# A change to a kernel

A Trainium2 kernel in Tile. Each change is traced through the code before it is run; then its result is given, and at the end why.

## The inputs

From the reference program:

~~~python
D_MODEL = 1024
BATCH = 1
SEQ = 1024
DEPTH = 2
GRID_W = 64
CTX_LEN = 256
HEAD_DIM = 64
A_HEADS = 8
A_KV_HEADS = 2
A_GROUP = A_HEADS // A_KV_HEADS
B_HEADS = 8
NA_ROWS = 8
NA_COLS = 16
Q_BLOCK = 128
ROPE_THETA = 10000.0
MLA_HEADS = 16
MLA_Q_LORA = 768
MLA_KV_LORA = 256
MLA_NOPE_DIM = 64
MLA_ROPE_DIM = 32
MLA_V_DIM = 64
D_FF = 2816
CONV_WIDTH = 3
N_MOD = 6
EPS = 1e-6
DEEPNORM_ALPHA = (2 * DEPTH) ** 0.25
DEEPNORM_BETA = (8 * DEPTH) ** -0.25
HEAD_SCALE = HEAD_DIM ** -0.5
MLA_SCALE = (MLA_NOPE_DIM + MLA_ROPE_DIM) ** -0.5
_A_Q = A_HEADS * HEAD_DIM
_A_KV = A_KV_HEADS * HEAD_DIM
_B_W = B_HEADS * HEAD_DIM
EVEN_IN_DIM = _A_Q + 2 * _A_KV + 3 * _B_W
EVEN_SPLITS = (_A_Q, _A_Q + _A_KV, _A_Q + 2 * _A_KV, _A_Q + 2 * _A_KV + _B_W, _A_Q + 2 * _A_KV + 2 * _B_W)
EVEN_OUT_DIM = (A_HEADS + B_HEADS) * HEAD_DIM
ODD_IN_DIM = MLA_Q_LORA + MLA_KV_LORA + MLA_ROPE_DIM
ODD_OUT_DIM = MLA_HEADS * MLA_V_DIM
kernel_name = 'hybrid_gqa_natten_mla_convglu_dit'
~~~

The reference program's inputs, by name, type and shape:

~~~text
x: float32 [1, 1024, 1024]
c: float32 [1, 1024]
ctx: float32 [1, 256, 1024]
c_ctx: float32 [1024]
l0_w_ada: float32 [1024, 6144]
l0_b_ada: float32 [6144]
l0_w_in: float32 [1024, 2304]
l0_q_gain: float32 [64]
l0_k_gain: float32 [64]
l0_rpb: float32 [8, 15, 31]
l0_w_out: float32 [1024, 1024]
l0_ln1_g: float32 [1024]
l0_ln1_b: float32 [1024]
l0_w_up: float32 [1024, 5632]
l0_conv_w: float32 [3, 2816]
l0_conv_b: float32 [2816]
l0_w_down: float32 [2816, 1024]
l0_ln2_g: float32 [1024]
l0_ln2_b: float32 [1024]
l1_w_ada: float32 [1024, 6144]
l1_b_ada: float32 [6144]
l1_w_in: float32 [1024, 1056]
l1_cq_gain: float32 [768]
l1_ckv_gain: float32 [256]
l1_w_uq: float32 [768, 1536]
l1_w_ukv: float32 [256, 2048]
l1_w_out: float32 [1024, 1024]
l1_ln1_g: float32 [1024]
l1_ln1_b: float32 [1024]
l1_w_up: float32 [1024, 5632]
l1_conv_w: float32 [3, 2816]
l1_conv_b: float32 [2816]
l1_w_down: float32 [2816, 1024]
l1_ln2_g: float32 [1024]
l1_ln2_b: float32 [1024]
~~~

## The kernel

This version passes the check below. Parts that the changes do not touch are left out, as marked.

~~~python
import heapq
import itertools
from contextlib import ExitStack
import concourse.bass as bass
import concourse.tile as tile
from concourse import mybir
from concourse.masks import make_identity
from concourse._compat import with_exitstack
F32 = mybir.dt.float32
F32R = mybir.dt.float32r
AF = mybir.ActivationFunctionType
ALU = mybir.AluOpType
AX = mybir.AxisListType
PSUM = bass.MemoryType.PSUM
DRAM = bass.MemoryType.DRAM
P = 128
D = 1024
KB = D // P
NX = 1024
NCTX = 256
NT = NX + NCTX
NTT = NT // P
# ... lines 23 to 26 left out
HEAD_SCALE = 0.125
# ... lines 28 to 30 left out
WINDOWS = (0, 8, 24, 32)
GQA_SCHED = {
    "period": 6.9, "sb": (-2.298, -2.26), "sa": (-1.989, -1.955), "m0": -1.631, "mx": -2.127, "mc": -1.747,
# ... lines 34 to 37 left out
NAT_SCHED = {
    "period": 4.1, "sb": (-2.129, -2.002), "sa": (-1.77, -1.658), "m0": -1.478, "mx": -1.975, "mc": -1.644,
# ... lines 40 to 43 left out
MLA_SCHED = {
    "period": 7.6, "sb": (-2.003, -1.947), "sa": (-1.783, -1.62), "m0": -1.211, "mx": -1.85, "mc": -1.583,
# ... lines 46 to 48 left out
def attention(tc, pa, pp, ident, mone, units, engines=("tensor", "scalar", "vector")):
# ... lines 50 to 54 left out
    def region(tag, sched):
# ... lines 56 to 62 left out
        return psum[:, 0 : sched["wide"]] if tag == "sa" else psum[:, 1536:2560]
    def plan_context(i, u, sched):
# ... lines 65 to 67 left out
        st = pa.tile([P, 3, 4], F32, name=f"st_{name}", tag="stc", bufs=2)
        scores, probs, tps, parts, avs = {}, {}, {}, {}, {}
        def score(h):
            ps = scores[h] = region("t", sched)
            passes = u["context"][h]["passes"]
            for j in range(2):
                for pi, (q, k) in enumerate(passes):
                    nc.tensor.matmul(
                        ps[:, j * 256 : j * 256 + 256], q[:, NX + j * P : NX + j * P + P], k[:, NX:NT],
                        start=pi == 0, stop=pi == len(passes) - 1,
                    )
        def maximum(h):
            nc.vector.reduce_max(
                st[:, 0, 2 * h : 2 * h + 2], scores[h].rearrange("p (j k) -> p j k", k=256), axis=AX.X, negate=True
            )
        def exponential(h):
            pt = probs[h] = pa.tile([P, 512], F32, name=f"p_{name}_{h}", tag="pc", bufs=2)
            for j in range(2):
                c = 2 * h + j
                nc.scalar.activation(
                    pt[:, j * 256 : j * 256 + 256], scores[h][:, j * 256 : j * 256 + 256], AF.Exp,
                    bias=st[:, 0, c : c + 1], scale=1.0, accum_out=st[:, 1, c : c + 1],
                )
            nc.gpsimd.tensor_tensor(
                st[:, 2, 2 * h : 2 * h + 2], st[:, 1, 2 * h : 2 * h + 2], mone[:, 0:2], ALU.pow
            )
            for j in range(2):
                x = pt[:, j * 256 : j * 256 + 256]
                nc.gpsimd.tensor_scalar(x, x, st[:, 2, 2 * h + j : 2 * h + j + 1], 0.0, op0=ALU.mult, op1=ALU.add)
        def transpose(h):
            tp = tps[h] = region("t", sched)
            for kt in range(2):
                for j in range(2):
                    o, c = (2 * kt + j) * P, j * 256 + kt * P
                    nc.tensor.transpose(tp[:, o : o + P], probs[h][:, c : c + P], ident)
            ph = pa.tile([P, 512], F32R, name=f"ph_{name}_{h}", tag="ph", bufs=5)
            pl = pa.tile([P, 512], F32R, name=f"pl_{name}_{h}", tag="pl", bufs=5)
            parts[h] = (ph, pl)
            nc.scalar.copy(ph, tp)
        def low(h):
            nc.vector.tensor_tensor(parts[h][1], tps[h], parts[h][0].bitcast(F32), ALU.subtract)
        def weighted(h):
            avs[h] = region("av", sched)
            for kt in range(2):
                for part, m in enumerate(parts[h]):
                    nc.tensor.matmul(
                        avs[h], u["context"][h]["v"][:, u["context"][h]["vc"] + kt, :],
                        m[:, kt * 256 : kt * 256 + 256], start=kt == 0 and part == 0, stop=kt == 1 and part == 1,
                    )
        def finish(h):
            tmp = pa.tile([64, 256], F32, name=f"avt_{name}_{h}", tag="avt", bufs=3)
            nc.scalar.copy(tmp, avs[h][64:128, :])
            nc.vector.tensor_add(u["y"][64 * h : 64 * h + 64, NX:NT], avs[h][0:64, :], tmp)
        for key, f in (("s", score), ("m", maximum), ("e", exponential), ("t", transpose), ("l", low)):
            for h in range(2):
                at(sc[key] + h * sc["d"], lambda f=f, h=h: f(h))
        gap = sched["av"] + 1 - sched["fin"]
        for n, f in enumerate((weighted, finish)):
            for h in range(2):
                at(sched["fin"] - 1 + (n + h + 1) * gap / 4, lambda f=f, h=h: f(h))
    def plan(i, u, sc):
        def at(t, f):
            heapq.heappush(ops, (i + sc["period"] * t, next(serial), f))
        name = u["name"]
        nq = 2
        win, bias = u.get("window", (None, None))
        nown = NTT - 2 if win is None else 16
# ... lines 135 to 174 stand in the diff
            for n, f in enumerate(lst):
                at(t0 + (t1 - t0) * n / len(lst), f)
        def probs(j):
            if pts[j] is None:
                pts[j] = pa.tile([P, NT], F32, name=f"p_{name}_{j}", tag="p", bufs=6)
            return pts[j]
        def source(j, n):
            bank, c0, w = segs[j][n]
            return u["s"][bank][:, c0 : c0 + w], sum(x[2] for x in segs[j][:n]), w
        def maximum(j, n):
            src, _, w = source(j, n)
            if bias is not None:
                nc.vector.tensor_tensor_reduce(
                    probs(j)[:, :w], src, bias[:, 384 * j : 384 * j + 640], -1.0, 3e38, ALU.add, ALU.min,
                    accum_out=st[:, j, 2:3],
                )
            elif len(segs[j]) == 1:
                nc.vector.reduce_max(st[:, j, 2:3], src, axis=AX.X, negate=True)
            else:
                nc.vector.reduce_max(st[:, j, n : n + 1], src, axis=AX.X)
        def both(j):
            nc.vector.tensor_scalar(
                st[:, j, 2:3], st[:, j, 0:1], st[:, j, 1:2], -1.0, op0=ALU.max, op1=ALU.mult
            )
        def exponential(j, n):
            src, o, w = source(j, n)
            pt = probs(j)[:, o : o + w]
            nc.scalar.activation(
                pt, src if bias is None else pt, AF.Exp, bias=st[:, j, 2:3], scale=1.0 if bias is None else -1.0,
                accum_out=st[:, j, 4 + n : 5 + n],
            )
        def normal(j):
            tot = st[:, j, 4:5]
            if len(segs[j]) == 2:
                tot = st[:, j, 6:7]
                nc.gpsimd.tensor_tensor(tot, st[:, j, 4:5], st[:, j, 5:6], ALU.add)
            nc.gpsimd.tensor_tensor(st[:, j, 7:8], tot, mone[:, 0:1], ALU.pow)
            for c in range(0, sum(x[2] for x in segs[j]), 640):
                pt = probs(j)[:, c : c + 640]
                nc.gpsimd.tensor_scalar(pt, pt, st[:, j, 7:8], 0.0, op0=ALU.mult, op1=ALU.add)
        for j in range(nq):
            for n in range(len(segs[j])):
                at(sc["m0" if j == 0 else "mx" if n == 0 else "mc"], lambda j=j, n=n: maximum(j, n))
                at(sc["e0" if j == 0 else "ex" if n == 0 else "ec"], lambda j=j, n=n: exponential(j, n))
            if len(segs[j]) == 2:
                at(max(sc["mx"], sc["mc"]) + 0.001, lambda j=j: both(j))
            at((max(sc["ex"], sc["ec"]) if j else sc["e0"]) + 0.001, lambda j=j: normal(j))
        blocks = {}
        for j in range(nq):
            if win is None:
                own, ctx0 = [(t, t * P) for t in range(8)], NX
            else:
                own = [(4 * win + j + t, 256 * j + t * P) for t in range(3)]
                ctx0 = 0 if j else 384
            for t, c in own + [(nown + t, ctx0 + t * P) for t in range(2)]:
                blocks.setdefault(t, []).append((j, c))
        groups, cur, w = [], [], 0
        for kt in sorted(blocks, key=lambda kt: (-len(blocks[kt]), kt)):
            bw = len(blocks[kt]) * P
            if w + bw > 512:
                groups.append((cur, w))
                cur, w = [], 0
            cur.append((kt, w, blocks[kt]))
            w += bw
        groups.append((cur, w))
# ... lines 240 to 243 left out
        def transpose(g):
# ... lines 245 to 250 left out
            ph = pa.tile([P, 512], F32R, name=f"ph_{nm}", tag="ph", bufs=5)
            pl = pa.tile([P, 512], F32R, name=f"pl_{nm}", tag="pl", bufs=5)
            parts[g] = (ph, pl)
            if g < ngp:
                raw = pa.tile([P, 512], F32, name=f"pr_{nm}", tag="pr", bufs=2)
# ... lines 256 to 266 left out
        def weighted(g):
# ... lines 268 to 270 left out
            for kt, off, bl in grp:
                bw = len(bl) * P
                q0 = bl[0][0] * P
                first = g == order[0] and kt == grp[0][0]
                last = g == order[-1] and kt == grp[-1][0]
                for part, m in enumerate(parts[g]):
                    nc.tensor.matmul(
                        u["av"][:, q0 : q0 + bw], u["v"][:, kt, :], m[:, off : off + bw],
                        start=first and part == 0, stop=last and part == 1, skip_group_check=True,
# ... lines 280 to 285 left out
        def finish():
            tmp = pa.tile([64, 256], F32, name=f"avt_{name}", tag="avt", bufs=3)
# ... lines 288 to 290 left out
            if "parts" in u:
                y = pa.tile([P, 256], F32, name=f"y_{name}", tag="ys", bufs=2)[r0 : r0 + 64]
# ... lines 293 to 299 left out
            dst = u["y"][r0 : r0 + 64, 0:NX]
            if win is None:
                dst = dst[:, u["qt"][0] * P : u["qt"][0] * P + 256]
            else:
                dst = dst.rearrange("p (r c) -> p r c", c=64)[:, :, 16 * win : 16 * win + 16]
                hi, lo = (a.rearrange("p (r c) -> p r c", c=16) for a in (hi, lo))
            nc.vector.tensor_add(dst, hi, lo)
# ... lines 307 to 309 left out
    with tc.manual_schedule(engines={getattr(nc, e).engine for e in engines}):
        early = pa.tile([P, 2], F32, name="early", tag="early", bufs=1)
        nc.scalar.activation(early, mone, AF.Exp)
        nxt, place = 0, 0
        while nxt < len(units) or ops:
            while nxt < len(units):
                sched, make = units[nxt]
                if ops and ops[0][0] < place + sched["period"] * (min(sched["sa"][0], sched["sb"][0]) - 0.01):
# ... lines 318 to 325 left out
def tile_hybrid_block(ctx: ExitStack, tc: tile.TileContext, *aps):
    nc = tc.nc
    A = dict(zip(_INS + _CONSTS, aps[:-1]))
# ... lines 329 to 332 left out
    def split_hi(dst, src, eng):
        if eng == "act":
            nc.scalar.copy(dst, src)
        elif eng == "dve":
            nc.vector.tensor_copy(dst, src)
        else:
            nc.gpsimd.tensor_scalar(dst, src, 1.0, 0.0, op0=ALU.mult, op1=ALU.add)
    def split_lo(dst, src, hi, eng):
        e = nc.vector if eng == "dve" else nc.gpsimd
        e.tensor_tensor(dst, src, hi.bitcast(F32), ALU.subtract)
# ... lines 343 to 349 left out
    dram = ctx.enter_context(tc.tile_pool(name="dram", bufs=1, space=DRAM))
# ... lines 351 to 373 left out
    def mod(l, c, j, m=None):
        a = mods[l][:, c, 8 * j : 8 * j + 8]
        return a if m is None else a[:, m : m + 1]
    def vec(l, name, m=None):
        o = {"g1": 0, "b1": 8, "g2": 16, "b2": 24, "w0": 32, "w1": 54, "w2": 76, "cb": 98}[name]
        n = 8 if o < 32 else 22
        a = vec_l[l][:, o : o + n]
        return a if m is None else a[:, m : m + 1]
    q_scr = [dram.tile([2, P, NT], F32, name=f"q_scr{i}") for i in range(8)]
    k_scr = [dram.tile([2, P, NT], F32, name=f"k_scr{i}") for i in range(5)]
    v_scr = dram.tile([NT, 10, P], F32, name="v_scr")
    y_scr = dram.tile([D, NT], F32, name="y_scr")
    x2_scr = dram.tile([D, NX], F32, name="x2_scr")
    q1_scr = [dram.tile([2, 256, NX], F32, name=f"q1_scr{i}") for i in range(4)]
    qr_scr = [dram.tile([2, P, NX], F32, name=f"qr_scr{i}") for i in range(4)]
    k1_scr = [dram.tile([2, 256, NT], F32, name=f"k1_scr{i}") for i in range(4)]
    v1_scr = [dram.tile([NT, 4, P], F32, name=f"v1_scr{i}") for i in range(4)]
    kr_scr = dram.tile([2, 32, NT], F32, name="kr_scr")
# ... lines 392 to 406 left out
    def ln_stats(src, pool, name):
        st = pool.tile([P, 2, 6], F32, name=f"st_{name}", tag="st", bufs=3)
        nc.vector.bn_stats(st[:, 0, :], src[:, 0:512])
        nc.vector.bn_stats(st[:, 1, :], src[:, 512:1024])
        mv = pool.tile([P, 2], F32, name=f"mv_{name}", tag="mv", bufs=3)
        nc.vector.bn_aggr(mv, st.rearrange("p a b -> p (a b)"))
# ... lines 413 to 421 left out
    wp = pw.enter_context(wait_pool("w0", "right"))
    def load_unit(w_ap, c0, n, name, pool_only=False):
        raw = wp.tile([P, KB, n], F32, name=f"wr_{name}", tag="wr", bufs=1)
        nc.sync.dma_start(raw, cols(w_ap[:, c0 : c0 + n]))
        def split():
            wh = wp.tile([P, KB, n], F32R, name=f"wh_{name}", tag="wh", bufs=2)
            wl = wp.tile([P, KB, n], F32R, name=f"wl_{name}", tag="wl", bufs=2)
            def steps():
                for i in range(0, KB, 2):
                    ks = slice(i, i + 2)
                    split_hi(wh[:, ks], raw[:, ks], "act")
                    split_lo(wl[:, ks], raw[:, ks], wh[:, ks], "pool" if pool_only or i % 4 == 0 else "dve")
# ... lines 434 to 436 left out
    def ada_piece(l, q, conds, ptile, tl):
# ... lines 438 to 455 left out
        def rows():
# ... lines 457 to 474 left out
        return column_sums(), rows()
# ... lines 476 to 490 left out
    with ExitStack() as es:
# ... lines 492 to 498 left out
        def ada_step(n):
            for rows in list(ada_late):
                if next(rows, 0) == 0:
                    ada_late.remove(rows)
            while n and (ada_state or ada_jobs):
                if not ada_state:
                    ada_state.append(
# ... lines 506 to 509 left out
                if next(ada_state[0][0], 0) == 0:
                    ada_late.append(ada_state.pop()[1])
# ... lines 512 to 561 left out
        def transposed_x(ci):
# ... lines 563 to 565 left out
            for k in range(KB):
# ... lines 567 to 571 left out
                dst = hT[ci][1][k]
                if k % 2:
                    nc.vector.tensor_copy(dst, pt[:, :cn])
                else:
                    nc.scalar.copy(dst, pt[:, :cn])
# ... lines 577 to 597 left out
            row = s0.tile([4, 512], F32, name=f"row_{b}", tag="row", bufs=2)
# ... lines 599 to 634 left out
        sums = [[psm(f"ps_f_{b}_{ci}") for ci in range(2)] for b in range(2)]
        short = pst("ps_f_2")
        for b in range(2):
            sums[b].append(short[:, b * 256 : b * 256 + 256])
        ada_block(1)
        for q in range(4):
            if q in (1, 2):
                ada_block(q + 1)
            for k in (2 * q, 2 * q + 1):
                for ci in range(3):
                    modulate(ci, k)
                for ci in range(3):
                    hh, hl = hT[ci]
                    for b in range(2):
                        f = slice(b * P, (b + 1) * P)
                        mvs = tiled(3, ci, hh[k]), tiled(3, ci, hl[k])
                        for i, (st, mv) in enumerate(three(wh[:, k, f], wl[:, k, f], *mvs)):
                            nc.tensor.matmul(
                                sums[b][ci] if ci == 2 else sums[b][ci].rearrange("p (b r c) -> p b r c", b=4, c=16),
                                st, mv, start=k == 0 and i == 0 and not (ci == 2 and b),
# ... lines 655 to 658 left out
        def load_vectors():
            for l in range(2):
# ... lines 661 to 668 left out
                vectors.append(r)
            perm_f = s1.tile([P, P], F32, name="perm_f", tag="t2", bufs=2)
            nc.sync.dma_start(perm_f, A["rot_perm"])
            vectors.append(perm_f)
# ... lines 673 to 683 left out
        def qk_tokens(ps, H, gi, t, name, done):
# ... lines 685 to 692 left out
            qn = s1.tile([P, 256], F32, name=f"qn_{name}", tag="qn", bufs=6)
            t1 = s1.tile([P, 256], F32, name=f"t1_{name}", tag="t1", bufs=2)
            t2 = s1.tile([P, 256], F32, name=f"t2_{name}", tag="t2", bufs=2)
            def scale():
                for h in range(H):
                    nc.vector.scalar_tensor_tensor(
                        qn[:, h * 64 : h * 64 + 64], ps[:, h * 64 : h * 64 + 64], ss[:, 2, h : h + 1], gbc[:, gi, :],
# ... lines 700 to 703 left out
                q3 = qn[:, :n].rearrange("p (h d) -> p h d", d=64)
                q4 = qn[:, :n].rearrange("p (h d e) -> p h d e", d=32, e=2)
# ... lines 706 to 716 left out
            def rotate():
                if t < 8:
                    nc.vector.tensor_add(qn[:, :n], t1[:, :n], t2[:, :n])
                done(qn)
            waiting.append([scale, rotate])
        waiting = []
        def step():
            ready, waiting[:] = list(waiting), []
            for w in ready:
                w.pop(0)()
                if w:
                    waiting.append(w)
# ... lines 729 to 750 left out
        def value_parts(dst, ps):
            src = ps.rearrange("p (h d) -> p h d", d=64)
            split_hi(dst[:, :, 0:64], src, "act")
            split_lo(dst[:, :, 64:128], src, dst[:, :, 0:64], "dve")
        silu_done = []
        def store_parts(ev, dst, c0, n):
            (nc.scalar if silu_done else nc.sync).dma_start(
                dst[:, :, c0 : c0 + n].rearrange("s c t -> c s t"), ev[:, :, :n].bitcast(F32)
            )
        def kv_handle(t, ps):
            vt = s1.tile([P, 2, P], F32R, name=f"vt_{t}", tag="vt", bufs=2)
            qk_tokens(ps[:, 0:128], 2, 1, t, f"k{t}", lambda qn: flush(t, qn, [k_scr[0]], "k"))
            value_parts(vt, ps[:, 128:256])
            nc.sync.dma_start(v_scr[t * P : (t + 1) * P, 0:2, :], vt.bitcast(F32))
        def flush(t, qn, dsts, name):
            for b, dst in enumerate(dsts):
# ... lines 767 to 770 left out
                nc.tensor.transpose(pt[:, (t % 4) * P : (t % 4 + 1) * P], qn[:, b * P : (b + 1) * P], ident)
                if t % 4 == 3 or t == NTT - 1:
                    n = (t % 4 + 1) * P
                    c0 = (t // 4) * 512
                    def parts(pt=pt, dst=dst, c0=c0, n=n, b=b):
# ... lines 776 to 778 left out
                        store_parts(ev, dst, c0, n)
                    waiting.append([parts])
        def feature_block(u, b, ci, ps):
            c0, cn = CHUNKS[ci]
            dst, sc = (q_scr[2 * u - 2 + b], HEAD_SCALE) if u < 5 else (k_scr[2 * u - 9 + b], 1.0)
# ... lines 784 to 788 left out
            store_parts(ev, dst, c0, cn)
# ... lines 790 to 801 left out
        for ui, u in list(enumerate(units))[1:]:
            wh, wl, split = loaded.pop(ui)
            run(split)
            if ui == 4:
                nc.vector.tensor_copy(silu_late, silu_c)
                silu_done.append(1)
# ... lines 808 to 810 left out
            if ui == 8:
                first = [
                    wp.tile([P, KB * 256], dt, name=f"first_{tag}", tag=tag, bufs=n)[:, :NT].bitcast(F32)
                    for tag, dt, n in (("wr", F32, 1), ("wh", F32R, 2), ("wl", F32R, 2))
                ]
                for s, r in enumerate((0, 64)):
                    nc.sync.dma_start(first[2][r : r + 64], q_scr[0][s, 0:64])
                for s in range(2):
                    for r in (0, 64):
                        nc.sync.dma_start(first[s][r : r + 64], k_scr[0][s, 0:64])
                first = [f.bitcast(F32R) for f in first]
            if u == 2:
                tok_unit(wh, wl, kv_handle, lambda: load_next(ui + 1))
            elif u < 2:
                def q_handle(t, ps, u=u):
                    qk_tokens(
                        ps, 4, 0, t, f"q{u}_{t}", lambda qn: flush(t, qn, [q_scr[2 * u], q_scr[2 * u + 1]], f"q{u}")
                    )
                tok_unit(wh, wl, q_handle, lambda: load_next(ui + 1))
            elif u >= 7:
                def v_handle(t, ps, u=u):
                    vt = s1.tile([P, 4, P], F32R, name=f"vn_{u}_{t}", tag="vn", bufs=2)
                    value_parts(vt, ps)
                    h0 = 2 + (u - 7) * 4
                    nc.scalar.dma_start(v_scr[t * P : (t + 1) * P, h0 : h0 + 4, :], vt.bitcast(F32))
                tok_unit(wh, wl, v_handle, lambda: load_next(ui + 1))
                assert ui < 8 or not (ada_late or ada_state or ada_jobs)
            else:
                for b in range(2):
                    for ci, (c0, cn) in enumerate(CHUNKS):
                        if b == 0 and ci == 1:
                            load_next(ui + 1)
                        split_step()
                        ps = pp.tile([P, 512], F32, name=f"ps_f{u}_{b}_{ci}", tag="mm", bufs=4)
                        hh, hl = hT[ci]
                        dst = ps[:, :cn]
                        if u == 4 and ci < 2:
                            dst = dst.rearrange("p (b r c) -> p b r c", b=4, c=16)
                        mm_acc(
                            dst,
                            [p3 for k in range(KB) for p3 in three(
                                wh[:, k, b * P : (b + 1) * P], wl[:, k, b * P : (b + 1) * P],
                                tiled(u, ci, hh[k]), tiled(u, ci, hl[k]))],
                        )
                        feature_block(u, b, ci, ps[:, :cn])
                        step()
                        ada_step(6 if cn == 512 else 4)
    manual.close()
    psA.close()
    pool_h.close()
    with pw, ExitStack() as es:
        pa = es.enter_context(wait_pool("att0", "left"))
        def load_v(h):
            v = pa.tile([P, 18, P], F32R, name=f"v_{h}", tag="v", bufs=2)
            if h < 2:
                nc.sync.dma_start(v[:, 0:NTT, :].bitcast(F32), v_scr[:, h, :].rearrange("(t p) c -> p t c", p=P))
                return v
            grid = v_scr[0:NX, h, :].rearrange("(g r c) d -> r c g d", r=4, c=64)
            for w, w0 in enumerate(WINDOWS):
                for r in range(4):
                    nc.sync.dma_start(
                        v[32 * r : 32 * r + 32, 4 * w : 4 * w + 4, :].bitcast(F32), grid[r, w0 : w0 + 32]
                    )
            nc.sync.dma_start(v[:, 16:18, :].bitcast(F32), v_scr[NX:NT, h, :].rearrange("(t p) c -> p t c", p=P))
            return v
        def load_k(src, h, name):
            k = pa.tile([P, 2, NT], F32R, name=f"k_{name}", tag="k", bufs=3)
            for r in (0, 64):
                nc.sync.dma_start(
                    k[r : r + 64].bitcast(F32), src[:, 64 * h : 64 * h + 64, :].rearrange("s d t -> d s t")
                )
            return k[:, 0, :], k[:, 1, :]
        def load_q(src, h, name):
# ... lines 884 to 890 stand in the diff
                tb = pa.tile([P, 3, 1024], F32, name=f"bias_{s}")
                nc.gpsimd.memset(tb[:, :, 384:640], 0.0)
                tables.append(tb)
        def load_bias(h):
            tb = tables[h % 2]
            for j in range(2):
                nc.sync.dma_start(tb[:, :, 640 * j : 640 * j + 384], A["l0_rpb"][h, j].rearrange("t p k -> p t k"))
            return [tb[:, (0, 1, 1, 2)[w], :] for w in range(4)]
        state = {}
        def y_done(pair, yt, qp):
            if qp == 3:
                nc.gpsimd.dma_start(y_scr[pair * P : (pair + 1) * P, :], yt)
        def prep(hd):
            if hd > 15 or hd in state:
                return
# ... lines 906 to 912 stand in the diff
                st["k"], st["v"] = state[f"ka{g}"], state[f"va{g}"]
                if hd == 2:
                    make_tables()
            else:
                b = hd - 8
                pr, j = b // 2, b % 2
                st["k"] = load_k(k_scr[1 + pr], j, f"b{b}")
                st["q"] = load_q(q_scr[4 + pr], j, f"b{b}")
                st["bias"] = load_bias(b)
                st["v"] = load_v(2 + b)
            if hd % 2 == 0:
                state["y", hd // 2] = wp.tile([P, NT], F32, name=f"y_{hd // 2}", tag="wl", bufs=2)
            state[hd] = st
        def unit(hd, qp):
            def make():
                prep(hd)
                if qp == 1:
                    prep(hd + 1)
# ... lines 931 to 937 stand in the diff
                    u["done"] = lambda: y_done(hd // 2, state["y", hd // 2], qp)
                if hd >= 8:
                    u["qt"], u["window"] = [qp, 4 + qp], (qp, st["bias"][qp])
                return u
            return make
        def context(hd):
            def make():
# ... lines 945 to 951 stand in the diff
        for hd in range(16):
            sched = GQA_SCHED if hd < 8 else NAT_SCHED
            for qp in range(4):
                units.append((sched, unit(hd, qp)))
                if hd % 2 and qp == 0:
                    units.append((sched, context(hd)))
        with wait_pool("psB", space=PSUM) as pp:
            attention(tc, pa, pp, ident, mone, units)
    def derived(l, pool):
        ncond = 2 if l == 0 else 1
        t = pool.tile([P, 2 + 2 * ncond, 8], F32, name=f"der1_{l}")
        nc.vector.tensor_scalar(t[:, 0, :], vec(l, "g1"), ALPHA, None, op0=ALU.mult)
        nc.vector.tensor_scalar(t[:, 1, :], vec(l, "b1"), ALPHA, None, op0=ALU.mult)
        for c in range(ncond):
            nc.vector.tensor_tensor(t[:, 2 + 2 * c, :], vec(l, "g1"), mod(l, c, 4), ALU.mult)
            nc.vector.tensor_tensor(t[:, 3 + 2 * c, :], vec(l, "b1"), mod(l, c, 4), ALU.mult)
            nc.vector.tensor_tensor(t[:, 3 + 2 * c, :], t[:, 3 + 2 * c, :], mod(l, c, 3), ALU.add)
        return t
    def groups_of(n, size=3):
        return [range(i, min(i + size, n)) for i in range(0, n, size)]
    SLOTS = (
        {"fw": 8, "fr": 2, "aw": 2, "c5": 5, "aa": 2, "ax": 3, "b1": 2},
        {"fw": 10, "fr": 3, "aw": 2, "c5": 8, "aa": 4, "xr": 2, "b1": 4},
    )
    def layer_tail(l, after, kept=None):
        chunks = CHUNKS if l == 0 else CHUNKS[:2]
        nt = NT if l == 0 else NX
        wide = 1536 if l == 0 else 1024
        es_t = ExitStack()
        T = es_t.enter_context(wait_pool(f"tail{l}", "left"))
        pp = es_t.enter_context(wait_pool(f"psT{l}", space=PSUM))
        def tl(tag, shape, name, dt=F32):
            if tag in placed:
                return placed.pop(tag)
            return T.tile([P] + list(shape), dt, name=name, tag=tag, bufs=SLOTS[l][tag])
        placed = {}
        def place(*tags):
            shapes = {"fr": (KB, P), "fw": (KB, P), "aw": (2, 512), "c5": (D,), "aa": (512,), "ax": (512,), "xr": (512,)}
            for tag in tags:
                first = tl(tag, shapes[tag], f"{tag}{l}_first", F32R if tag == "fw" else F32)
                placed[tag] = first
        def ps3(name):
            return pp.tile([P, wide], F32, name=name, tag="w3", bufs=2)
        def ps1(name):
            return pp.tile([P, 512], F32, name=name, tag="b1", bufs=SLOTS[l]["b1"])
        def feature_tile(ci, name):
            n = chunks[ci][1]
            return T.tile([P, n], F32, name=name, tag=f"acc{n}", bufs=16 if n == 512 else 8)
        def chunk_tiles(kind, ci):
            n = chunks[ci][1]
            tag = "a16" if n == 512 else "a8"
            return tuple(
                (kept[0] if kept else T).tile(
                    [P, KB, n], F32R, name=f"{kind}{l}_{ci}{s}", tag=tag, bufs=4 if n == 512 else 2
# ... lines 1006 to 1020 left out
        def load_w(src, name, shape=(KB, P), eng=("pool", "pool")):
# ... lines 1022 to 1039 left out
        def load_wo(ci, m):
            first = ci == 0 and m == 0
            wo.append(
                load_w(
                    cols(A[f"l{l}_w_out"][:, m * P : (m + 1) * P]), f"o{l}_{ci}_{m}",
                    eng=("act" if first else "pool", "dve" if m % 2 or first else "pool"),
# ... lines 1046 to 1071 left out
        def normalise(ci, j, name, residual=None, tag="c5", later=None):
            z = tl(tag, (D,), f"z{name}_{ci}_{j}")
            for half in range(2):
# ... lines 1075 to 1080 left out
                if residual is None:
# ... lines 1082 to 1088 left out
            if later is not None:
                later.append((mv, rs))
# ... lines 1091 to 1096 left out
        def back(ci, zs, name, scales, dst, residual):
            c0, cn = chunks[ci]
            hh, hl = dst
            for m in range(KB):
# ... lines 1101 to 1108 left out
                if residual is not None:
# ... lines 1110 to 1112 left out
        def ln1(ci):
# ... lines 1114 to 1116 left out
            for j in range(cn // P):
                xt = None
                if l == 0:
                    xt = tl("aw", (D,), f"xk_{ci}_{j}")
                    r0 = c0 + j * P
                    nc.sync.dma_start(xt, x2d[r0 : r0 + P, :] if ci < 2 else ctx2d[r0 - NX : r0 - NX + P, :])
                zs.append(normalise(ci, j, f"a{l}", xt))
# ... lines 1124 to 1142 left out
        def conv(f, g):
            cv = tl("c5", (nt,), f"cv{l}_{f}")
            nc.scalar.activation(cv, g[:, :nt], AF.Identity, bias=vec(l, "cb", f), scale=vec(l, "w1", f))
            for s0, s1 in ((0, NX), (NX, NT))[: 2 if l == 0 else 1]:
                nc.vector.scalar_tensor_tensor(
                    cv[:, s0 + 1 : s1], g[:, s0 : s1 - 1], vec(l, "w0", f), cv[:, s0 + 1 : s1],
# ... lines 1149 to 1178 left out
        def last_down(rs, ci, o=0, n=None):
# ... lines 1180 to 1183 left out
            for ms in groups_of(KB, wide // w):
# ... lines 1185 to 1192 left out
                for i, m in enumerate(ms):
                    src, gate, dst = ps[:, i * w : i * w + n], mod(l, ci // 2, 5, m), acc[m][ci][:, o : o + n]
                    if i == 2 and w == 512:
                        t = tl("ax", (512,), f"pdt{l}_{ci}_{o}_{m}_{len(rs)}")
                        nc.scalar.activation(t[:, :n], src, AF.Copy, scale=gate)
                        nc.gpsimd.tensor_tensor(dst, t[:, :n], dst, ALU.add)
                    else:
                        nc.vector.scalar_tensor_tensor(dst, src, gate, dst, op0=ALU.mult, op1=ALU.add)
# ... lines 1201 to 1213 left out
        prev = rows = None
        for f in range(NF):
            g = up(f, 0, order)
            end = f == NF - 1
            if prev is not None and not end:
# ... lines 1219 to 1221 left out
            last, prev = prev, glu(f, cv, v)
            if end:
                left = [last, prev]
            if rows is not None:
                run(rows)
                rows = None
            if l == 0 and f < 16:
                sums, rows = ada_piece(1, f % 12, (f // 12,), ps1, tl)
# ... lines 1230 to 1232 left out
        K = {"l": l, "T": T, "tl": tl, "ps3": ps3, "ps1": ps1, "acc": acc, "chunks": chunks,
             "chunk_tiles": chunk_tiles, "feature_tile": feature_tile, "normalise": normalise, "back": back,
             "load_w": load_w, "last_down": lambda ci, which=slice(0, 2), **kw: last_down(left[which], ci, **kw)}
        after(K)
        es_t.close()
    def layer1_head(K):
# ... lines 1239 to 1247 left out
        def ln2(ci):
# ... lines 1249 to 1251 left out
            for j in range(cn // P):
                yield
                zs.append(K["normalise"](ci, j, "b", tag=("aw", "aw", "c5", "fw")[j] if ci == 0 else "c5"))
# ... lines 1255 to 1266 left out
        def load_tables():
            for nm, d in (("sin", sinT), ("cos", cosT)):
                d[0] = tl("aw", (NX,), f"{nm}T")
                nc.sync.dma_start(d[0], A[f"{nm}_t"])
        raw_c, sums = {}, {}
        def w_in(cis, g):
            width = (P, P, P if g < 2 else 32)
            ws = []
            for b in range(3):
                n = width[b]
                c0 = (3 * g + b) * P
                ws.append(
# ... lines 1279 to 1310 left out
        def rotary_key(ci, src):
            c0, cn = CHUNKS[ci]
            kr = tl("ax", (512,), f"kr_{ci}")[0:32, :cn]
            nc.scalar.copy(kr, src)
            if ci < 2:
                run(rotate(kr, slice(c0, c0 + cn), 32, f"k{ci}"))
            for n in range(2):
                part = tl("ax", (512,), f"krp_{ci}_{n}", F32R)[0:32, :cn]
                if n == 0:
                    kh = part
                    split_hi(kh, kr, "act")
                else:
                    split_lo(part, kr, kh, "dve")
                nc.sync.dma_start(kr_scr[n, :, c0 : c0 + cn], part.bitcast(F32))
# ... lines 1325 to 1375 left out
        def store_parts(ps, dst, n, name):
            for c0 in range(0, n, 512):
# ... lines 1378 to 1383 left out
                for s, part in enumerate((hi, lo)):
                    nc.sync.dma_start(dst[s, :, c0 : c0 + cn], part.bitcast(F32))
        def up_k(g, wh, wl):
            for b in range(2):
# ... lines 1388 to 1396 left out
                store_parts(ps, k1_scr[g][:, b * P : (b + 1) * P, :], NT, f"kev_{g}_{b}")
# ... lines 1398 to 1430 left out
        def up_q(g):
            hi = [tl("fw", (6, P), f"uqh_{g}_{b}", F32R) for b in range(3)]
            lo = [tl("c5", (6, P), f"uql_{g}_{b}", F32R) for b in range(3)]
            for kk in range(3):
# ... lines 1435 to 1440 left out
                ks = slice(2 * kk, 2 * kk + 2)
                for b in range(3):
# ... lines 1443 to 1446 left out
                    dh, dl = [w[b][:, ks].rearrange("p k (h d) -> p k h d", d=d) for w in (hi, lo)]
# ... lines 1448 to 1458 left out
            raw = tl("c5", (NX,), f"qev_{g}")
            nc.scalar.copy(raw, block(2)[:, :NX])
            yield
            halves = [slice(ci * 512, ci * 512 + 512) for ci in range(2)]
            turns = [rotate(raw[:, tok], tok, P, f"q{g}_{ci}") for ci, tok in enumerate(halves)]
            for turn in turns:
                next(turn)
            store_parts(block(0), q1_scr[g][:, 0:P, :], NX, f"qev_{g}_0")
            yield
            for turn in turns:
                run(turn)
            store_parts(raw, qr_scr[g], NX, f"qev_{g}_2")
            store_parts(block(1), q1_scr[g][:, P : 2 * P, :], NX, f"qev_{g}_1")
        down = K["last_down"]
        run(down(0, slice(0, 1)))
        run(down(0, slice(1, 2)))
        weave(ln2(0), itertools.chain(down(1), down(2)), "aabaabbabbb")
        run(ln2(1))
        load_tables()
        for g in (2, 0, 1):
            w_in((0,), g)
        run(ln2(2))
        norms = [rms(0, 6, 2), rms(0, 0, 6)]
        for n in norms:
            next(n)
        w_in((1, 2), 2)
        for n in norms:
            run(n)
        norms = [rms(1, 6, 2), rms(2, 6, 2)]
        for n in norms:
            next(n)
        w_in((1, 2), 0)
        for n in norms:
            run(n)
        norms = [None, rms(1, 0, 6)]
        w_in((1, 2), 1)
        next(norms[1])
        kv = up_kv(0)
        for _ in range(2):
            next(kv)
        run(norms[1])
        weave(up_q(0), kv, "")
        for g in range(1, 4):
            weave(up_q(g), up_kv(g), "babababa" if g < 3 else "bbababa")
    layer_tail(0, layer1_head)
    keep = ExitStack()
    py = keep.enter_context(wait_pool("y1", "right"))
    y1 = [
        tuple(py.tile([P, KB, 512], F32R, name=f"y1_{ci}{s}", tag="a16", bufs=4) for s in "hl") for ci in range(2)
    ]
    with ExitStack() as es:
        pa = es.enter_context(wait_pool("att1", "left"))
        pk = es.enter_context(wait_pool("att1k", "right"))
        pf = es.enter_context(wait_pool("att1f", "right"))
        pp = es.enter_context(wait_pool("psH", space=PSUM))
        state1 = {}
        def prep1(hd):
# ... lines 1516 to 1530 stand in the diff
            def make():
                prep1(hd)
# ... lines 1533 to 1542 stand in the diff
            return make
        units = [(MLA_SCHED, unit1(hd, qp)) for hd in range(16) for qp in range(4)]
        attention(tc, pa, pp, ident, mone, units)
    def finish(K):
        T = K["T"]
        gb = T.tile([P, 2, D], F32, name="gb_last")
        nc.sync.dma_start(gb[:, 0, :], A["l1_ln2_g"].rearrange("(o d) -> o d", o=1).broadcast_to([P, D]))
        nc.sync.dma_start(gb[:, 1, :], A["l1_ln2_b"].rearrange("(o d) -> o d", o=1).broadcast_to([P, D]))
        for ci, o, n in ((0, 0, 512), (1, 0, 512)):
            run(K["last_down"](ci, o=o, n=n))
            for j0 in range(o // P, (o + n) // P, 2):
                later = []
                zs = [K["normalise"](ci, j, "c", later=later) for j in (j0, j0 + 1)]
                for j, z in enumerate(zs):
                    mv, rs = later[j]
                    nc.vector.scalar_tensor_tensor(z, z, mv[:, 0:1], gb[:, 0, :], op0=ALU.subtract, op1=ALU.mult)
                    if j and ci:
                        nc.vector.scalar_tensor_tensor(z, z, rs[:, 0:1], gb[:, 1, :], op0=ALU.mult, op1=ALU.add)
                    else:
                        nc.scalar.mul(z, z, rs[:, 0:1])
                        nc.gpsimd.tensor_tensor(z, z, gb[:, 1, :], ALU.add)
                    t = 4 * ci + j0 + j
                    nc.sync.dma_start(out[t * P : (t + 1) * P, :], z)
    layer_tail(1, finish, (py, y1))
    keep.close()
_INS = [
    "x", "c", "ctx", "c_ctx",
    "l0_w_ada", "l0_b_ada", "l0_w_in", "l0_q_gain", "l0_k_gain", "l0_rpb", "l0_w_out", "l0_ln1_g", "l0_ln1_b",
    "l0_w_up", "l0_conv_w", "l0_conv_b", "l0_w_down", "l0_ln2_g", "l0_ln2_b",
    "l1_w_ada", "l1_b_ada", "l1_w_in", "l1_cq_gain", "l1_ckv_gain", "l1_w_uq", "l1_w_ukv", "l1_w_out",
    "l1_ln1_g", "l1_ln1_b", "l1_w_up", "l1_conv_w", "l1_conv_b", "l1_w_down", "l1_ln2_g", "l1_ln2_b",
]
_CONSTS = ["cos_q", "sin_q", "cos_r", "sin_r", "cos_t", "sin_t", "rot_perm"]
_OUTS = [((1024, 1024), "float32")]
def _constants(np):
    def rope(rot):
        pos = np.arange(NX)
        rows = (pos // 64).astype(np.float32)
        cols = (pos % 64).astype(np.float32)
        half = rot // 2
        inv = np.float32(10000.0) ** (-np.arange(0, half, 2, dtype=np.float32) / np.float32(half))
        ang = np.concatenate([rows[:, None] * inv, cols[:, None] * inv], axis=-1).astype(np.float32)
        cos = np.repeat(np.cos(ang.astype(np.float64)), 2, axis=1).astype(np.float32)
        sin = np.repeat(np.sin(ang.astype(np.float64)), 2, axis=1).astype(np.float32)
        return cos, sin
    sign = np.array([-1.0, 1.0], np.float32)
    cos_q, sin_q = rope(64)
    cos_r, sin_r = rope(32)
    perm = np.zeros((P, P), np.float32)
    for i in range(0, P, 2):
        perm[i + 1, i] = -1.0
        perm[i, i + 1] = 1.0
    return {
        "cos_q": cos_q, "sin_q": sin_q * np.tile(sign, 32), "cos_r": cos_r, "sin_r": sin_r * np.tile(sign, 16),
        "cos_t": np.ascontiguousarray(np.tile(cos_r.T, (4, 1))), "sin_t": np.ascontiguousarray(np.tile(sin_r.T, (4, 1))),
        "rot_perm": perm,
    }
def _laid_out(np, inputs):
    arrays = {n: np.ascontiguousarray(inputs[n]) for n in _INS}
    arrays["x"] = arrays["x"].reshape(NX, D)
    arrays["ctx"] = arrays["ctx"].reshape(NCTX, D)
    start = np.clip(np.arange(64) - 8, 0, 48)
    bias = np.full((8, 2, 3, P, 384), NEG, np.float32)
    for j in range(2):
        qr, kr = 8 * j + np.arange(8), 4 * j + np.arange(12)
        rs = np.clip(qr - 4, 0, 8)[:, None]
        row_ok = (kr >= rs) & (kr < rs + 8)
        row = kr[None] - qr[:, None] + 7
        for t, w in enumerate((0, 1, 3)):
            qc, kc = 16 * w + np.arange(16), WINDOWS[w] + np.arange(32)
            col_ok = (kc >= start[qc][:, None]) & (kc < start[qc][:, None] + 16)
            col = kc[None] - qc[:, None] + 15
# ... lines 1615 to 1620 left out
def kernel(**inputs):
# ... lines 1622 to 1628 left out
    for name, a in _laid_out(_np, inputs).items():
        arrays[f"in_{name}_dram"] = a
        args.append(nc.dram_tensor(f"in_{name}_dram", a.shape, _mybir.dt.from_np(a.dtype), kind="ExternalInput").ap())
    for i, (shape, dtype) in enumerate(_OUTS):
        dt = _mybir.dt.from_np(_np.dtype(dtype))
        args.append(nc.dram_tensor(f"out_{i}_dram", shape, dt, kind="ExternalOutput").ap())
# ... lines 1635 to 1637 left out
    return r.results[0]["out_0_dram"].reshape(1, NX, D)
~~~

## The check

Each version is built for the chip and then run in the instruction-level simulator with its race detector on. The run must end, and the outputs must be finite and agree with the reference within bounds. A version can fail by a data race, a semaphore race, a deadlock, NaN or inf, wrong values, a read of memory that it has not written, or a refusal by the build. The simulator fills memory that was never written with NaN and refuses most reads of bytes that still belong to an earlier tile. Tile gives a tile its slot at its first write; tiles of one tag take their slots in the order in which the code first writes them, while other ready work may be reordered; a deadlock over slots is found when the kernel is built. The race detector takes semaphore waits and drains, with what follows from them, as order. Queue order serves between TensorE's matmuls and transposes, except in the row-tile case below; on another engine it does not order a compute instruction's write after an earlier compute instruction's read, whatever the distance. It also counts as data races, when nothing orders them, two engines on one PSUM bank and 32-partition quadrant, reads included; two matmuls from different row tiles of one tiling mode into one bank and quadrant; and two Pool instructions in which different Q7 cores both read or both write the same 16 partitions, the cores being counted from each operand's start partition. A wait on an engine's compute instruction covers its earlier compute instructions. Most reads of SBUF or PSUM bytes last written under another tensor's name are refused, padding included.

## Change 1, to the kernel above

~~~diff
--- before.py
+++ after.py
@@ -135,40 +135,46 @@
         u["s"] = {}
         st = pa.tile([P, 2, 8], F32, name=f"st_{name}", tag="st", bufs=6)
         pts = [None] * nq
-        def seg(when, bank, c, k0, w, j, rows=None):
+        def seg(bank, c, k0, w, j, n0, rows=None):
             qc = slice(u["qt"][j] * P, u["qt"][j] * P + P)
-            lst = []
+            lst, thin = [], []
             while w:
                 e = min(c + w, (c // 512 + 1) * 512)
-                def go(c=c, e=e, k0=k0):
+                n = n0 + len(lst)
+                def keys(k, c=c, e=e, k0=k0):
+                    if rows is None:
+                        return k[:, k0 : k0 + e - c]
+                    w0 = WINDOWS[win]
+                    return k[:, 0:NX].rearrange("p (r c) -> p r c", c=64)[:, rows : rows + 12, w0 : w0 + 32]
+                def go(c=c, e=e, keys=keys):
                     if bank not in u["s"]:
                         u["s"][bank] = region(bank, sc)
                     for pi, (q, k) in enumerate(u["passes"]):
-                        if rows is None:
-                            ks = k[:, k0 : k0 + e - c]
-                        else:
-                            w0 = WINDOWS[win]
-                            ks = k[:, 0:NX].rearrange("p (r c) -> p r c", c=64)[:, rows : rows + 12, w0 : w0 + 32]
-                        nc.tensor.matmul(
-                            u["s"][bank][:, c:e], q[:, qc], ks, start=pi == 0, stop=pi == len(u["passes"]) - 1
-                        )
+                        nc.tensor.matmul(u["s"][bank][:, c:e], q[:, qc], keys(k), start=pi == 0, stop=False)
+                def last(c=c, e=e, keys=keys, n=n):
+                    q, k = u["thin"][n % len(u["thin"])]
+                    nc.tensor.matmul(u["s"][bank][:, c:e], q[:, qc], keys(k), start=False, stop=True)
                 lst.append(go)
+                thin.append(last)
                 w -= e - c
                 k0 += e - c
                 c = e
-            when.extend(lst)
-        la, lb = [], []
+            return lst, thin
+        def beside(*pieces):
+            full, thin = zip(*pieces)
+            full, thin = sum(full, []), sum(thin, [])
+            def rest():
+                for f in thin:
+                    f()
+            return [*full, rest]
         if win is None:
-            seg(la, "sa", 0, 0, 1024, 0)
-            seg(la, "sa", 1024, NX, 256, 0)
-            seg(la, "sa", 1280, NX, 256, 1)
-            seg(lb, "sb", 0, 0, 1024, 1)
+            la = beside(seg("sa", 0, 0, 1024, 0, 0), seg("sa", 1024, NX, 256, 0, 2))
+            la += beside(seg("sa", 1280, NX, 256, 1, 3))
+            lb = beside(seg("sb", 0, 0, 1024, 1, 0))
             segs = [[("sa", 0, 1280)], [("sb", 0, 1024), ("sa", 1280, 256)]]
         else:
-            seg(la, "sa", 128, 0, 384, 0, rows=0)
-            seg(la, "sa", 512, NX, 256, 0)
-            seg(lb, "sb", 256, NX, 256, 1)
-            seg(lb, "sb", 512, 0, 384, 1, rows=4)
+            la = beside(seg("sa", 128, 0, 384, 0, 0, rows=0), seg("sa", 512, NX, 256, 0, 1))
+            lb = beside(seg("sb", 256, NX, 256, 1, 0), seg("sb", 512, 0, 384, 1, 1, rows=4))
             segs = [[("sa", 128, 640)], [("sb", 256, 640)]]
         for key, lst in (("sa", la), ("sb", lb)):
             t0, t1 = sc[key]
@@ -884,7 +890,11 @@
             q = pa.tile([P, NT], F32R, name=f"q_{name}", tag="q", bufs=3)
             for s, r in enumerate((0, 64)):
                 nc.sync.dma_start(q[r : r + 64].bitcast(F32), src[s, 64 * h : 64 * h + 64, :])
-            return q
+            return q, load_low(src, h, name)
+        def load_low(src, h, name):
+            ql = pa.tile([P, NT], F32R, name=f"ql_{name}", tag="ql", bufs=3)
+            nc.sync.dma_start(ql[64:P].bitcast(F32), src[0, 64 * h : 64 * h + 64, :])
+            return ql
         tables = []
         def make_tables():
             for s in range(2):
@@ -906,7 +916,9 @@
             st = {}
             if hd < 8:
                 g = hd // 4
-                st["q"] = load_q(q_scr[hd // 2], hd % 2, f"a{hd}") if hd else first[2]
+                st["q"] = (
+                    load_q(q_scr[hd // 2], hd % 2, f"a{hd}") if hd else (first[2], load_low(q_scr[0], 0, "a0"))
+                )
                 if hd % 4 == 0:
                     state[f"ka{g}"] = load_k(k_scr[0], g, f"a{g}") if hd else first[:2]
                     state[f"va{g}"] = load_v(g)
@@ -931,7 +943,8 @@
                 st = state[hd]
                 u = {
                     "name": f"{hd}_{qp}", "qt": [2 * qp, 2 * qp + 1], "half": hd % 2, "v": st["v"],
-                    "passes": [(st["q"], st["k"][0]), (st["q"], st["k"][1])],
+                    "passes": [(st["q"][0], st["k"][0])],
+                    "thin": [(st["q"][0][0:64], st["k"][1][0:64]), (st["q"][1][64:P], st["k"][1][64:P])],
                     "y": state["y", hd // 2],
                 }
                 if hd % 2:
@@ -945,7 +958,7 @@
                 heads = []
                 for h in (hd - 1, hd):
                     st = state[h]
-                    heads.append({"passes": [(st["q"], st["k"][0]), (st["q"], st["k"][1])], "v": st["v"], "vc": 8 if h < 8 else 16})
+                    heads.append({"passes": [(st["q"][0], st["k"][0]), (st["q"][0], st["k"][1])], "v": st["v"], "vc": 8 if h < 8 else 16})
                 return {"name": f"c{hd}", "context": heads, "y": state["y", hd // 2]}
             return make
         units = []
@@ -1516,15 +1529,23 @@
             if hd > 15 or hd in state1:
                 return
             g, j = hd // 4, hd % 4
-            pool, load = (pk, nc.sync) if hd else (pf, nc.gpsimd)
+            pool, load = pk if hd % 2 else pf, nc.sync if hd else nc.gpsimd
             v = (pa if hd else pf).tile([P, NTT, P], F32R, name=f"v1_{hd}", tag="v", bufs=3 if hd else 1)
-            q = pool.tile([96, 2, NX], F32R, name=f"q1_{hd}", tag="q", bufs=2 if hd else 1)
-            k = pool.tile([96, 2, NT], F32R, name=f"k1_{hd}", tag="k", bufs=2 if hd else 1)
+            q = pool.tile([P, 3, NX], F32R, name=f"q1_{hd}", tag="q", bufs=1)
+            k = pool.tile([P, 3, NT], F32R, name=f"k1_{hd}", tag="k", bufs=1)
+            nope, rope = slice(64 * j, 64 * j + 64), slice(32 * j, 32 * j + 32)
+            qn, qr, kn, kr = (
+                a.rearrange("s d t -> d s t")
+                for a in (q1_scr[g][:, nope], qr_scr[g][:, rope], k1_scr[g][:, nope], kr_scr)
+            )
             for dst, src in (
-                (q[0:64], q1_scr[g][:, 64 * j : 64 * j + 64]), (q[64:96], qr_scr[g][:, 32 * j : 32 * j + 32]),
-                (k[0:64], k1_scr[g][:, 64 * j : 64 * j + 64]), (k[64:96], kr_scr),
+                *((q[0:64, i], qn[:, 0]) for i in range(2)), *((q[64:96, i], qr[:, 0]) for i in range(2)),
+                (q[96:P, 0], qr[:, 1]), (q[96:P, 1], qn[0:32, 1]),
+                (k[0:64, 0:2], kn), (k[64:96, 0:2], kr), (k[96:P, 0], kr[:, 0]), (k[96:P, 1], kn[0:32, 0]),
+                *((q[r : r + 32, 2], qn[32:64, 1]) for r in range(0, P, 32)),
+                *((k[r : r + 32, 2], kn[32:64, 0]) for r in range(0, P, 32)),
             ):
-                load.dma_start(dst.bitcast(F32), src.rearrange("s d t -> d s t"))
+                load.dma_start(dst.bitcast(F32), src)
             load.dma_start(v.bitcast(F32), v1_scr[g][:, j, :].rearrange("(t p) c -> p t c", p=P))
             state1[hd] = (k, q, v)
         def unit1(hd, qp):
@@ -1533,10 +1554,10 @@
                 if qp == 1:
                     prep1(hd + 1)
                 k, q, v = state1[hd]
-                kh, kl, qh, ql = k[:, 0, :], k[:, 1, :], q[:, 0, :], q[:, 1, :]
                 u = {
                     "name": f"m{hd}_{qp}", "qt": [2 * qp, 2 * qp + 1], "half": hd % 2, "v": v,
-                    "passes": [(qh, kh), (qh, kl), (ql, kh)],
+                    "passes": [(q[:, i, :], k[:, i, :]) for i in range(2)],
+                    "thin": [(q[r : r + 32, 2, :], k[r : r + 32, 2, :]) for r in range(0, P, 32)],
                 }
                 u["parts"] = [t[:, hd // 2, qp % 2 * 256 : qp % 2 * 256 + 256] for t in y1[qp // 2]]
                 return u
~~~

### Trace

1. The diff, hunk by hunk.
- `plan`/`seg`: each score piece is split into full passes (`go`, all `stop=False`) and one `last` matmul taken from `u["thin"][n % len(u["thin"])]`. `beside` issues all `go`, then all `last` back to back. Touches PSUM regions "sa" and "sb".
- `load_q`/`load_low`: new tag "ql" (`[P, NT]` F32R, bufs=3), with only `ql[64:P]` written, from `src[0]`.
- `prep`: head 0 gets `load_low(q_scr[0], 0, "a0")`.
- `unit`: one full pass, two thin operands at rows 0:64 and 64:128.
- `context`: passes index `st["q"][0]`.
- `prep1`: `q`, `k` become `[P, 3, ·]`, bufs=1, in `pk` for odd heads and `pf` for even heads; 16 loads.
- `unit1`: two full passes, four thin operands of 32 rows.

2. Are the layer 0 products right? `q` holds hi in rows 0:64 and lo in 64:128; `load_k` fills both halves, so `k[:, 0]` is kh twice and `k[:, 1]` kl twice. The full pass gives qh·kh + ql·kh. Thin 0 is `q[0:64]`·`kl[0:64]` = qh·kl. Thin 1 is `ql[64:P]`·`kl[64:P]`; `load_low` copies `src[0]`, the hi part, so again qh·kl. Only lo·lo is dropped, a term layer 1 already omitted. `ql[0:64]` is never written, and `st["q"][1][64:P]` is the only read. For head 0, `first[1]` is written at rows 0 and 64 by `for r in (0, 64)`. The context passes keep the old operands.

3. Are the layer 1 products right? Slot 0: q = [nope hi, rope hi, rope lo], k = [nope hi, rope hi, rope hi]: hh for all 96 dims, plus lh for rope. Slot 1: q = [nope hi, rope hi, nope lo 0:32], k = [nope lo, rope lo, nope hi 0:32]: hl for all, plus lh for nope 0:32. Slot 2: nope lo 32:64 against nope hi 32:64, copied to all four quadrants. The three old passes are covered once each. All 128 rows of the three slots are written. Shapes match: `k[0:64, 0:2]` is [64, 2, 1280], as is `kn`; `kr` is [32, 2, 1280].

4. Banks, at 512 fp32 columns each. `region` ends with `psum[:, 0 : sched["wide"]] if tag == "sa" else psum[:, 1536:2560]`, so without a window "sa" is banks 0 to 2 and "sb" banks 3 and 4, unless the omitted lines of `region` return earlier for these tags.
- No window, `la`: go(0:512, bank 0), go(512:1024, bank 1), go(1024:1280, bank 2), rest n = 0, 1, 2; then go(1280:1536, bank 2), rest n = 3.
- `lb`: go(bank 3), go(bank 4), rest n = 0, 1.
- Window, `la`: 128:512 in bank 0 (n = 0), 512:768 in bank 1 (n = 1). `lb`: 256:512 in bank 3 (n = 0), 512:896 in bank 4 (n = 1).

5. Does a later `start=True` clear an open group's bits? The Trainium skill, PSUM — Partial Sum Buffer, states that the first-matmul flag clears the written-bits of the whole bank. Bank 2 is the only one shared by two pieces. The piece at 1024:1280 gets its `last` in the first `rest`, before go(1280:1536) starts; that order is why `la +=` uses a second `beside`. `la` and `lb` interleave only across different banks. No sum is overwritten.

6. Do thin matmuls from different row tiles meet in one bank? Inside one `rest` each targets a different bank. Across rests:
- Layer 0, two thin operands: bank 0 gets n = 0 (row 0), bank 1 n = 1 (row 64). Bank 2 gets n = 2, `2 % 2 = 0`, row tile 0 on 1024:1280, and then n = 3, `3 % 2 = 1`, row tile 64 on 1280:1536.
- Layer 1, four thin operands: bank 2 gets n = 2 (rows 64:96), then n = 3 (rows 96:128).
In both layers two matmuls of one tiling mode (K = 64, or K = 32) and different row tiles write bank 2 on all four quadrants, since `q[:, qc]` gives 128 output partitions. The check counts this pair as a race, and queue order does not serve across row tiles. The Trainium skill, PSUM — Partial Sum Buffer, says different row tiles may not access one bank at the same time and software must synchronise them.

7. What stands between n = 2 and n = 3? On TensorE: `last` n = 2, then go(1280:1536), a full 128-row matmul (two in layer 1), then `last` n = 3. The columns are disjoint and lie in the same `psum` tensor, so no data dependency joins them, and two TensorE instructions get queue order only. Could a chain of waits join them? `maximum(0, 0)` reads "sa" 0:1280 and so waits on n = 2. With GQA_SCHED, `la` has 6 entries over (-1.989, -1.955): the first rest at index 3, about -1.972; go at -1.966; the last rest at -1.961. `m0` is -1.631, later than all three, so that read follows n = 3 and cannot sit between. MLA: "sa" (-1.783, -1.62) and `m0` -1.211 give the same picture. An unrelated TensorE wait in that short gap would have to lead back to n = 2 or a later TensorE instruction. One period step of 0.006·6.9 ≈ 0.04 unit leaves little room, and it would have to hold for every GQA and MLA unit.
The one remaining closer is the full-array matmul between them. Queue order holds from thin to full and from full to thin. The Trainium skill, TensorE: Matmul & The Clock Gate, reports that matmuls start and end in program order, and a full-array matmul occupies every row group. Whether the detector chains order through it is not printed. The check's wording names the pair by tiling mode, bank and quadrant, and gives no such exemption.

8. Across units, does a bank see different row tiles? Bank 0 always takes n = 0, bank 1 n = 1, bank 3 n = 0, bank 4 n = 1. Bank 2 goes from n = 3 of one unit to n = 2 of the next, but the next go(1024:1280) overwrites columns that `exponential` read, so it waits on ScalarE, which waited on TensorE. That wait closes it.

9. Slots and space. With bufs=1, head hd+2 reuses the slot of head hd. `prep1(hd + 1)` is called at `qp == 1` of hd, after all units of hd−1 are planned; the load waits for their matmuls, and those depend on no later load, apart from the queue position on `nc.sync`, whose earlier entries are older heads. No cycle shows. Layer 1 q and k: before, pk 2·(8192 + 10240) plus pf 18432 = 55296 B; now 2·(12288 + 15360) = 55296 B. Equal. Layer 0 adds 3·5120 = 15360 B to "att0"; the total cannot be formed, as other pools are left out. Operands start at partitions 0, 32, 64, 96, the legal tile positions, with both operands on the same rows.

10. Weighing. Values, written bytes, written-bits and slots hold. The open fault is bank 2, written by row tiles n = 2 and n = 3 with no wait between, first met in GQA head 0, unit 0. It passes only if the full matmul between them counts as order. A space refusal at build is possible but unsupported by printed sums. The forecast is a data race on PSUM bank 2.

Verdict before the run: it fails with a data race (chance of passing: 42 in 100).

### Result

The version failed with a data race.

~~~text
PsumBankConflict: PSUM bank conflict (core 0): PE WRITE(psum_3973) and the earlier PE WRITE(psum_3973) both use PSUM bank 2, partitions 0-31, and nothing orders them: the earlier instruction is PE instruction #2097 and engine PE is only synchronized with PE instructions through #2087. PSUM collision: two Tensor Engine matmuls from different row tiles (stationary operands at SBUF partitions 0 and 64, tiling mode 64x128) write the same PSUM bank quadrant (partitions 0-127 and 0-127) without ordering. The PE array runs different row tiles of one tiling mode concurrently; on trn2 this is NRT error 1004 (PSUM_COLLISION) at 4 or more fp32 columns per matmul and silently wrong sums at 1-2 columns.
Prior Instruction I-3994 :  PE Matmult out=[dt.float32@psum_3973_set+1024:[[4096, 128], [1, 256]]] in=[dt.float32r@first_wh_3650_set+1024:[[2048, 64], [1, 256]], dt.float32r@first_wl_3651_set:[[2048, 64], [1, 128]]] start_tensor_calc=False stop_tensor_calc=True tile_size=(64, 128) tile_position=(0, 0) 
Current Instruction I-3996 :  PE Matmult out=[dt.float32@psum_3973_set+1280:[[4096, 128], [1, 256]]] in=[dt.float32r@first_wh_3650_set+132096:[[2048, 64], [1, 256]], dt.float32r@ql_a0_3978_set+82048:[[1280, 64], [1, 128]]] start_tensor_calc=False stop_tensor_calc=True tile_size=(64, 128) tile_position=(64, 0)  update:S[PE_49]+=8
~~~

## Trying a fix

Step 6 found it: the message's pair at offsets 1024 and 1280 of psum_3973 is thin pieces n = 2 and n = 3 in bank 2, partitions 0 and 64, mode 64x128. The full matmul that step 7 weighed gives no order. Both pieces need one row tile.

~~~diff
--- before.py
+++ after.py
@@ -170,5 +170,5 @@
         if win is None:
             la = beside(seg("sa", 0, 0, 1024, 0, 0), seg("sa", 1024, NX, 256, 0, 2))
-            la += beside(seg("sa", 1280, NX, 256, 1, 3))
+            la += beside(seg("sa", 1280, NX, 256, 1, 2))
             lb = beside(seg("sb", 0, 0, 1024, 1, 0))
             segs = [[("sa", 0, 1280)], [("sb", 0, 1024), ("sa", 1280, 256)]]
~~~

Both pieces of bank 2 now take n = 2: row 0 in layer 0, row 64 in layer 1, so queue order serves. Every thin operand pair holds the same product, so the sums stay. Banks 0, 1, 3 and 4 already keep one row tile each, across units and in the window branch too. No tile or load changes. What remains is a later fault hidden by this early stop, such as layer 1's loads or its 32-row tiles; a pass is likely. Chance of passing: 86 in 100.

The patched version passed the check.

The pass confirms that one row tile for bank 2's two context pieces suffices; the patched version was not run on a chip. It cures the fault. "Both pieces need one row tile" is too strong: a semaphore wait would also do. Given up is the choice of different row tiles for that pair. In layer 1, n = 3 no longer occurs, so slot 2's copies at rows 96:128 are loaded unused and could go.

## Why change 1 failed

The rule stands in the message and in the Trainium skill, PSUM — Partial Sum Buffer: different row tiles may not write one bank at once, and software must order them. The passing kernel wrote the same columns, but every score matmul of a unit used the same rows, so queue order served.

Chip harm from this pair is unsettled: the message gives error 1004 for two such matmuls without order, but by the page that step 7 names matmuls start and end in program order, and here a full-array matmul stands between the two.

The trace in hindsight. Step 6 decided it. One count is false: step 1 gives `prep1` 16 loads, while the printed loop holds 18, with the load of `v` besides; nothing in the forecast rests on it. Step 4 rested on the left-out lines of `region`; the message's bank 2 confirms it for the two context pieces of "sa". Step 7 left open whether the full matmul between the pair counts as order; the result shows that it does not for the detector. The layer 1 pair, rows 64:96 and 96:128, was not reached, and the same edit removes it. The space doubt of steps 9 and 10 is settled: the patched version keeps "ql" and the new `q`, `k` tiles, and it built.

To carry over. When a change splits a matmul into row-tiled pieces, list per PSUM bank the start row of every piece that writes it. Two pieces of one tiling mode in one bank and quadrant need the same row tile, or an order between them that follows from semaphore waits or drains; the check does not take disjoint columns or a full-array matmul in between as order.
